# A change to a kernel

A Trainium2 kernel in raw Bass. Each change is traced through the code before it is run; then its result is given, and at the end why.

## The inputs

From the reference program:

~~~python
D_MODEL = 2048
BATCH = 1
SEQ = 256
DEPTH = 2
N_MIXERS = 2
N_ATTN_LAYERS = (DEPTH + 1) // 2
N_CONV_LAYERS = DEPTH // 2
HEAD_DIM = 128
N_HEADS = D_MODEL // HEAD_DIM
N_KV_HEADS = 4
N_REP = N_HEADS // N_KV_HEADS
IDX_HEADS = 16
IDX_DIM = 64
TOPK_MAX = 256
Q_BLOCK = 128
CONV_WIDTH = 3
FFN_HIDDEN = int(math.ceil(8 * D_MODEL / 3 / 256) * 256)
ROPE_THETA = 10000.0
RMS_EPS = 1e-6
Q_COLS = N_HEADS * HEAD_DIM
KV_COLS = N_KV_HEADS * HEAD_DIM
QI_COLS = IDX_HEADS * IDX_DIM
ATTN_IN_COLS = Q_COLS + 2 * KV_COLS + QI_COLS + IDX_DIM + IDX_HEADS
ATTN_SPLITS = (Q_COLS, Q_COLS + KV_COLS, Q_COLS + 2 * KV_COLS,
               Q_COLS + 2 * KV_COLS + QI_COLS, Q_COLS + 2 * KV_COLS + QI_COLS + IDX_DIM)
kernel_name = "hybrid_dsa_shortconv_swiglu"
_drawn_inputs = setup_inputs
def setup_inputs(seed: int = 0) -> dict:
    key = jax.random.key(seed)
    ks = jax.random.split(key, 16)
    f32 = jnp.float32
    def w(k, shape, fan_in):
        return jax.random.normal(k, shape, f32) * (fan_in ** -0.5)
    def gain(k, shape):
        return 1.0 + 0.02 * jax.random.normal(k, shape, f32)
    na, nc = N_ATTN_LAYERS, N_CONV_LAYERS
    return {
        "x": jax.random.normal(ks[0], (BATCH, SEQ, D_MODEL), f32),
        "attn_norm": gain(ks[1], (na, D_MODEL)),
        "attn_w_in": w(ks[2], (na, D_MODEL, ATTN_IN_COLS), D_MODEL),
        "attn_q_norm": gain(ks[3], (na, HEAD_DIM)),
        "attn_k_norm": gain(ks[4], (na, HEAD_DIM)),
        "attn_w_out": w(ks[5], (na, N_HEADS * HEAD_DIM, D_MODEL), N_HEADS * HEAD_DIM),
        "conv_norm": gain(ks[6], (nc, D_MODEL)),
        "conv_w_in": w(ks[7], (nc, D_MODEL, 3 * D_MODEL), D_MODEL),
        "conv_w": w(ks[8], (nc, CONV_WIDTH, D_MODEL), CONV_WIDTH),
        "conv_w_out": w(ks[9], (nc, D_MODEL, D_MODEL), D_MODEL),
        "ffn_norm": gain(ks[10], (DEPTH, D_MODEL)),
        "ffn_w_gate": w(ks[11], (DEPTH, D_MODEL, FFN_HIDDEN), D_MODEL),
        "ffn_w_up": w(ks[12], (DEPTH, D_MODEL, FFN_HIDDEN), D_MODEL),
        "ffn_w_down": w(ks[13], (DEPTH, FFN_HIDDEN, D_MODEL), FFN_HIDDEN),
    }
def setup_inputs(seed=0):
    import zlib
    import numpy as np
    out = dict(_drawn_inputs(seed))
    spreads = {}
    factors = {'attn_q_norm': 8.0, 'attn_k_norm': 8.0, 'conv_norm': 2.828, 'ffn_norm': 3.277}
    for name, (base, spread) in spreads.items():
        noise = np.random.default_rng([zlib.crc32(name.encode()), seed]).standard_normal(out[name].shape)
        drawn = base * np.exp(spread * noise) if base else spread * noise
        out[name] = jnp.asarray(drawn.astype(out[name].dtype))
    for name, factor in factors.items():
        out[name] = (out[name] * factor).astype(out[name].dtype)
    return out
~~~

## The kernel

This version passes the check below. Parts that the changes do not touch are left out, as marked.

~~~python
from contextlib import ExitStack
import numpy as np
import concourse.bass as bass
from concourse import mybir
from concourse.alu_op_type import AluOpType as ALU
ACT = mybir.ActivationFunctionType
F32 = mybir.dt.float32
F32R = mybir.dt.float32r
AX_X = mybir.AxisListType.X
P = 128
TOK = 256
D = 2048
KT = D // P
HEADS, KV, REP, HD = 16, 4, 4, 128
# ... lines 15 to 22 left out
WIDE, NARROW = 512, 256
# ... lines 24 to 27 left out
FRONT = ((D + 2 * KV * HD + 12 * ID, 4 * ID + ID + IH), (D + 2 * KV * HD, 6 * ID), (D + 2 * KV * HD + 6 * ID, 6 * ID),
         (D, KV * HD), (D + KV * HD, KV * HD), *((g * REP * HD, REP * HD) for g in range(KV)))
KI_AT = 4 * ID
WI_AT = KI_AT + ID
K_BLOCK, V_BLOCK, Q_BLOCK = 3, 4, 5
# ... lines 33 to 50 left out
def trunk(nc, x, attn_w_in, attn_w_out, conv_w_in, conv_w_out, w_gate, w_up, w_down,
          gains, head_gains, conv_taps, tables_h, tables_i, ident, bounds, out):
    with ExitStack() as ctx:
        def sb(name, shape, dt=F32, stack=ctx):
            return stack.enter_context(nc.sbuf_tensor(name, shape, dt))
        def sem(name):
            return ctx.enter_context(nc.semaphore(name))
# ... lines 58 to 94 left out
        rows = sb("rows", [P, 2, WIDE], stack=part)
        tab_i = sb("tab_i", [P, 2, 2, ID], stack=part)
        tab_h = sb("tab_h", [P, 2, 2, HD], stack=part)
        hgain = sb("hgain", [P, 4, HD], stack=part)
        tab_q = sb("tab_q", [P, 2, 2, HD], stack=part)
        tab_k = sb("tab_k", [P, 2, 2, HD], stack=part)
# ... lines 101 to 106 left out
        k_ss = sb("k_ss", [P, 2, KV], stack=part)
        k_inv = sb("k_inv", [P, 2, KV], stack=part)
        kr = sb("kr", [P, KV, TOK], stack=part)
        v_rows = sb("v_rows", [P, 2, KV * HD], stack=part)
# ... lines 111 to 118 left out
        pt = sb("pt", [P, 1536], stack=part)
# ... lines 120 to 136 left out
        act_rows, gate_rows, b_rows, junk_rows = (by_rows(buf) for buf in (total, gated, b_part, square))
        scaled = total
        mixed = gated[:, 0:2, :].rearrange("p a (b t) -> p (a b) t", b=2)
        whole_hidden = total[:, 0:2, :]
        mixed_hidden = total[:, 2:4, :].rearrange("p a (b t) -> p (a b) t", b=2)
        sh = xs[:, KT // 2:, :].rearrange("p k (b t) -> p (k b) t", b=2)
# ... lines 143 to 151 stand in the diff
        in_small = sem("in_small")
        loaded = [sem(f"loaded{i}") for i in range(DEEP)]
        hi_done = sem("hi_done")
        lo_done = sem("lo_done")
        slot_used = sem("slot_used")
        const_set = sem("const_set")
# ... lines 158 to 180 left out
        ss_summed = sem("ss_summed")
        root_taken = sem("root_taken")
        rs_ready = sem("rs_ready")
        x_turned = sem("x_turned")
        x_low = sem("x_low")
        first_summed = sem("first_summed")
# ... lines 187 to 194 stand in the diff
        index_added = sem("index_added")
        wt_ready = sem("wt_ready")
        score_set = sem("score_set")
        score_made = sem("score_made")
        rel_done = sem("rel_done")
        score_step = sem("score_step")
        top_step = sem("top_step")
        mask_ready = sem("mask_ready")
        tab_made = sem("tab_made")
        k_squared = sem("k_squared")
        k_root = sem("k_root")
        k_inverse = sem("k_inverse")
        k_ready = sem("k_ready")
        k_turned = sem("k_turned")
# ... lines 209 to 212 left out
        q_turned = sem("q_turned")
# ... lines 214 to 249 left out
        def bcast(ap, tiles):
            return ap.unsqueeze(1).to_broadcast([P, tiles, ap.shape[1]])
        def per_tile(ap, width):
            return ap.unsqueeze(2).to_broadcast([P, ap.shape[1], width])
# ... lines 254 to 258 left out
        def merged(*steps):
            out = {}
            for part_steps in steps:
                for at, some in part_steps.items():
                    out[at] = out.get(at, []) + some
            return out
# ... lines 265 to 277 left out
        def rope_heads(b):
            return (KI_AT + ID if b == 0 else 6 * ID if b < K_BLOCK else WIDE), ID if b < K_BLOCK else HD
        def rope_table(b):
            return tab_i if b < K_BLOCK else tab_k if b == K_BLOCK else tab_q
        def rope_no(b):
            return b if b < V_BLOCK else b - 1
        def by_head(buf, b):
            cols, dim = rope_heads(b)
            return buf[:, :, 0:cols].rearrange("p a (h d) -> p a h d", d=dim)
        def per_head(tab, heads_of):
            return tab.unsqueeze(2).to_broadcast([P, 2, heads_of, tab.shape[2]])
        def at_slot(steps, b, count=FRONT_SLOTS):
# ... lines 290 to 331 left out
        def _(sp):
            def load(n, pos, rows_of, width):
                k = rows_of.shape[0] // P
                if not isinstance(n, int) or n >= DEEP:
                    sp.wait_ge(lo_done, n - (DEEP - (2 if pos % 2 == 0 else 1)))
                dst = stage[:, pos, 0:k * width].rearrange("p (k n) -> p k n", k=k)
                sp.dma_start(dst, rows_of.rearrange("(k p) n -> p k n", p=P)).then_inc(loaded[pos], 16)
# ... lines 339 to 341 left out
            def load_x(cols, arrived):
                sp.dma_start(res[:, :, cols], x[:, cols].rearrange("(a p) n -> p a n", p=P)).then_inc(arrived, 16)
# ... lines 344 to 346 left out
            sp.dma_start(mat.ap(), ident).then_inc(in_ident, 16)
# ... lines 348 to 394 left out
            for j in range(3):
                cols = slice(WIDE * j, WIDE * (j + 1))
                sp.wait_ge(out_ready, j + 1)
                sp.dma_start(out[:, cols].rearrange("(a p) n -> p a n", p=P), res[:, :, cols]).then_inc(stored, 16)
# ... lines 399 to 403 left out
        def _(pe):
            def stream_rows(n, banks, tiles, operand, ready=None, place=0, after=None, first_half=None):
                for s in range(tiles // 2):
                    pe.wait_ge(lo_done, n + s + 1)
                    slot = (place + s) % RING
                    for kk in range(2):
# ... lines 410 to 412 left out
                        cols = slice(kk * WIDE, (kk + 1) * WIDE)
                        for a in range(2):
                            bank = ps[:, banks[a], :]
                            hi = operand[:, k, a * P:(a + 1) * P]
                            lo = operand[:, k, TOK + a * P:TOK + (a + 1) * P]
                            pe.matmul(bank, hi, w_hi[:, slot, cols], start=k == 0, stop=False)
                            pe.matmul(bank, hi, w_lo[:, slot, cols], start=False, stop=False)
                            mm = pe.matmul(bank, lo, w_hi[:, slot, cols], start=False, stop=k == tiles - 1)
                            if first_half is not None and k == tiles - 1 and a == 0:
                                mm.then_inc(first_half, 1)
# ... lines 423 to 435 stand in the diff
                    x_low_done(pe, h - 4)
                for m in range(2):
                    for a in range(2):
                        at = TOK * m + P * a
                        col = 2 * P * h + P * m
                        mm = pe.transpose(ps[:, X_BANKS[h % 4], at:at + P], res[:, a, col:col + P], IDENT)
                mm.then_inc(res_turned if h % 2 else x_turned, 1)
            def turn_res(q, j):
# ... lines 444 to 448 left out
                elif j:
                    pe.wait_ge(x_scaled, 16 * (q // 2) + 4 * j)
                elif q == 1:
                    pe.wait_ge(o_read, 2 * KV)
# ... lines 453 to 455 left out
            def front_slot(b, s):
                width = FRONT[b][1]
                slot = s % RING
                if s == 0 and b >= 2:
                    pe.wait_ge(front_taken, 2 * (b - 1))
# ... lines 461 to 463 left out
                for kk in range(2):
                    k = 2 * s + kk
                    cols = slice(kk * width, (kk + 1) * width)
                    for a in range(2):
                        bank = ps[:, FRONT_BANKS[b % 2][a], 0:width]
                        hi, lo = half(xs, k, a)
                        pe.matmul(bank, hi, w_hi[:, slot, cols], start=k == 0, stop=False)
                        pe.matmul(bank, hi, w_lo[:, slot, cols], start=False, stop=False)
                        mm = pe.matmul(bank, lo, w_hi[:, slot, cols], start=False, stop=k == KT - 1)
                mm.then_inc(slot_used, 1)
            def index_turn(b):
                if b == 0:
                    pe.wait_ge(index_added, 1)
                else:
                    pe.wait_ge(front_roped, b + 1)
                    pe.wait_ge(rel_done, b)
                for m in range(3):
                    for a in range(2):
                        at = TOK * (m % 2) + P * a
                        mm = pe.transpose(ps[:, 6 + m // 2, at:at + P], roped[:, a, P * m:P * (m + 1)], IDENT)
                mm.then_inc(index_turned, 1)
            def score_heads(i):
                pe.wait_ge(index_copied, min(i + 1, 3))
                if i:
                    pe.wait_ge(rel_done, i)
                for h, (b, tile, odd) in enumerate(SCORE_HEADS[i]):
                    half_of = slice(ID * odd, ID * odd + ID)
                    for a, (c0, c1) in enumerate(COLS):
                        mm = pe.matmul(ps[:, 4 + h, c0:c1], qir[half_of, b, tile, a * P:(a + 1) * P],
                                       qir[half_of, 0, 2, 0:c1 - c0], start=True, stop=True)
                mm.then_inc(score_made, 1)
            def turn_heads(done):
                for h in range(4):
                    for a in range(2):
                        at = TOK * (h % 2) + P * a
                        mm = pe.transpose(ps[:, 6 + h // 2, at:at + P], roped[:, a, HD * h:HD * (h + 1)], IDENT)
                mm.then_inc(done, 1)
            def turn_k():
                pe.wait_ge(k_ready, 1)
                pe.wait_ge(rel_done, 4)
                turn_heads(k_turned)
            def turn_q(p):
                pe.wait_ge(front_roped, rope_no(Q_BLOCK + p) + 1)
# ... lines 507 to 510 left out
                turn_heads(q_turned)
# ... lines 512 to 526 left out
            def outputs(p):
                pe.wait_ge(front_taken, 2 * V_BLOCK + 2)
                pe.wait_ge(pt_copied, 2 * p + 1)
                keys = [v_rows[:, a, HD * p:HD * (p + 1)] for a in range(2)]
                pe.matmul(ps[:, 4, :], keys[0], pt[:, 0:512], start=True, stop=True).then_inc(o_made, 1)
                pe.wait_ge(pt_copied, 2 * p + 2)
                later = heads(pt, 1)
# ... lines 534 to 539 left out
            def ao_slot(at):
                j, s = AO_SLOTS[at]
                if s == 0:
                    if j < 2:
                        pe.wait_ge(front_taken, 2 * (len(FRONT) - 1 + j))
# ... lines 545 to 549 left out
                for kk in range(2):
                    k = 2 * s + kk
                    cols = slice(kk * WIDE, (kk + 1) * WIDE)
                    for a in range(2):
                        bank = ps[:, ROW_BANKS[j % 2][a], :]
                        hi, lo = half(hs, k, a)
                        pe.matmul(bank, hi, w_hi[:, at % RING, cols], start=k == 0, stop=False)
# ... lines 557 to 563 stand in the diff
            for p in range(KV):
# ... lines 565 to 577 stand in the diff
            for at in range(len(AO_SLOTS)):
                ao_slot(at)
                for step in steps.get(at, ()):
                    step()
            def turn_hidden(blocks):
                pe.wait_ge(hid_made, 2 * blocks + 2)
# ... lines 584 to 601 left out
            def half_slot(slot, kk):
                cols = slice(kk * WIDE, (kk + 1) * WIDE)
                return w_hi[:, slot, cols], w_lo[:, slot, cols]
# ... lines 605 to 643 left out
            def evicted_of_down(layer, u, bank):
                if bank == P1:
                    pe.wait_ge(p1_taken, LAYER_UNITS * layer + BLOCKS + u + 1)
                elif bank in (P5, P6, P7):
# ... lines 648 to 654 left out
            def ffn(layer, first, q):
                def free_at_first(bank):
                    if bank in (P2, P4):
                        pe.wait_ge(res_added, 4 * q - 1)
                    elif bank in (P1, P5):
                        pe.wait_ge(res_added, 4 * q)
                    elif bank in (P6, P7):
                        pe.wait_ge(x_scaled, 16 * layer + 16)
                def body(i, first_time):
# ... lines 664 to 669 left out
                    for kp in range(KT // 2):
# ... lines 671 to 678 left out
                        else:
# ... lines 680 to 682 left out
                            elif kp == 1:
# ... lines 684 to 689 left out
            def down(layer, first):
                blocks = BLOCKS * (layer + 1)
                for u in range(2):
                    n = first + FT * u
                    def bank_free(bank):
# ... lines 695 to 698 left out
                        if bank in (P6, P7):
                            if u == 0:
                                pe.wait_ge(hidden_ready, blocks)
                            elif layer == 0:
# ... lines 703 to 705 left out
                    for j, (kp, side) in enumerate(DOWN_SLOTS):
# ... lines 707 to 709 left out
                        elif side == 0:
# ... lines 711 to 727 left out
            for i in range(CONV_UNITS):
                n = S_CV + 24 * i
                def bank_free(bank):
# ... lines 731 to 734 left out
                    elif bank in (P1, P5):
                        pe.wait_ge(y_done, i)
                    elif bank in (P6, P7):
# ... lines 738 to 740 left out
                for kp in range(KT // 2):
                    if i == 0 and kp % 2 == 0:
                        pe.wait_ge(xs_ready, 4 * 2 + kp // 2 + 1)
                    if kp in CONV_PAIRS[i]:
                        if i == 0:
                            pe.wait_ge(conv_mixed_ready, CONV_PAIRS[0].index(kp) + 1)
                        elif i == 1:
# ... lines 748 to 754 left out
                    elif kp == 0:
# ... lines 756 to 761 left out
            for j in range(4):
                if j == 0:
                    pe.wait_ge(evicted, conv_evicts(CONV_UNITS - 1) + EVICT_NO[P2])
                elif j == 1:
# ... lines 766 to 773 left out
        def _(act):
# ... lines 775 to 842 left out
                act.wait_ge(first_summed, 1)
                act.wait_ge(const_set, 2)
                nc.scalar.activation(root[:, 0, :], ssum[:, 0, :], ACT.Sqrt, bias=eps[:, 0:1],
                                     scale=1.0 / D).then_inc(first_root, 1)
            def evict(b):
                act.wait_ge(slot_used, FRONT_SLOTS * (b + 1))
# ... lines 849 to 856 stand in the diff
                                         ACT.Copy, scale=rs[:, 0, a:a + 1]).then_inc(front_taken, 1)
            def head_weights():
                act.wait_ge(front_taken, 2)
                nc.scalar.activation(wt[:, :, :], rows[:, :, WI_AT:WI_AT + IH], ACT.Copy,
                                     scale=IH ** -0.5 * ID ** -0.5).then_inc(wt_ready, 1)
            def index_copy(b):
                act.wait_ge(index_turned, b + 1)
                nc.scalar.activation(qir[:, b, :, :].rearrange("p m t -> p (m t)"),
                                     ps[:, 6:8, :].rearrange("p b c -> p (b c)")[:, 0:3 * TOK],
                                     ACT.Copy).then_inc(index_copied, 1)
            def relu(i):
                act.wait_ge(score_made, i + 1)
                act.wait_ge(score_set, 1)
                if i:
                    act.wait_ge(score_step, 8 * i)
                nc.scalar.activation(index_scores[:, :, :], ps[:, 4:8, 0:384], ACT.Relu).then_inc(rel_done, 1)
            def head_squares(b, sums_of, done):
                act.wait_ge(front_taken, 2 * b + 2)
                for a in range(2):
                    for h in range(4):
                        cols = slice(HD * h, HD * (h + 1))
                        nc.scalar.activation(squared[:, a, cols], rows[:, a, cols], ACT.Square,
                                             accum_out=sums_of[:, a, h:h + 1]).then_inc(done, 1)
            def k_squares():
                head_squares(K_BLOCK, k_ss, k_squared)
            def root_k():
                act.wait_ge(k_squared, 2 * KV)
                nc.scalar.activation(k_inv[:, :, :], k_ss[:, :, :], ACT.Sqrt, bias=eps[:, 0:1],
                                     scale=1.0 / HD).then_inc(k_root, 1)
            def copy_k():
                act.wait_ge(k_turned, 1)
                nc.scalar.activation(kr[:, :, :].rearrange("p h t -> p (h t)"),
                                     ps[:, 6:8, :].rearrange("p b c -> p (b c)"), ACT.Copy).then_inc(kr_ready, 1)
            def q_squares(p):
                head_squares(Q_BLOCK + p, q_ss, q_squared)
# ... lines 892 to 897 left out
            def copy_q(p):
                act.wait_ge(q_turned, p + 1)
# ... lines 900 to 909 left out
            def copy_pt(p):
                if p:
                    act.wait_ge(o_made, 2 * p)
                for a, (c0, c1) in enumerate(((0, 512), (512, 1536))):
                    act.wait_ge(pt_made, 2 * p + a + 1)
                    nc.scalar.activation(pt[:, c0:c1], ps_heads[:, c0:c1], ACT.Copy).then_inc(pt_copied, 1)
            def out_high(p):
                for a in range(2):
                    act.wait_ge(o_made, 2 * p + a + 1)
                    nc.scalar.activation(hs[:, 4 * p:4 * p + 4, a * P:(a + 1) * P],
                                         ps[:, 4 + a, :].rearrange("p (h q) -> p h q", h=4), ACT.Copy).then_inc(o_hi, 1)
            act.preload_act_table(ACT.Sqrt)
            act.dma_start(gain.ap(), gains).then_inc(in_gain, 16)
            act.wait_ge(in_gain, 16)
# ... lines 924 to 930 stand in the diff
                     (5, 1): [copy_k], (5, 3): [lambda: evict(V_BLOCK)]}
            for p in range(KV):
                at = Q_BLOCK + 1 + p
                steps = merged(steps, {(at, 3): [lambda p=p: evict(Q_BLOCK + p)], (at, 4): [lambda p=p: q_squares(p)],
                                       (at, 5): [lambda p=p: root_q(p)], (at, 6): [lambda p=p: copy_q(p)],
                                       (at + 1, 0): [lambda p=p: exps(p, 0)], (at + 1, 1): [lambda p=p: exps(p, 1)],
# ... lines 937 to 945 left out
            def norm_steps(q, j):
                steps = {4: [lambda: res_square(q, j)], 6: [lambda: forms_high(q, j)]}
                forms = [lambda kp=kp: mixed_x_high(q, kp) for kp in MIXED_BY_CHUNK[j]]
                steps = merged(steps, {9 if j == 3 else 7: forms})
                return steps if j < 3 else merged(steps, {9: [lambda: take_root(q)]})
# ... lines 951 to 986 left out
            def ffn(layer, first, q):
# ... lines 988 to 1005 left out
                unit(0, merged(norm_steps(q, 3), {15: [lambda: act.wait_ge(rs_ready, q)]}))
# ... lines 1007 to 1010 left out
                return merged(unit_steps(last), {6: [lambda: hidden_high(BLOCKS * layer + last, last)]})
# ... lines 1012 to 1018 left out
            def down(layer, first, before):
# ... lines 1020 to 1024 left out
                unit_slots(first, FT, DN_PAIRS, count(0), merged(before, forms, {TAKE_SLOT: [take(0)]}))
                unit_slots(first + FT, FT, DN_PAIRS, count(1),
                           merged({TAKE_SLOT: [take(1)]}, {} if layer else two_norm_steps(0)))
                return merged(two_norm_steps(2), {9: [lambda: take_root(2)]})
# ... lines 1029 to 1062 left out
            def conv(before):
                forms = {at: [lambda s=s: conv_forms_high(s, CONV_FORMS[s])] for s, at in enumerate((8, 10, 22))}
                before = merged(before, {10: [lambda: act.wait_ge(rs_ready, 2)]}, forms)
                for i in range(CONV_UNITS):
# ... lines 1067 to 1069 left out
                    unit_slots(n, 24, CONV_PAIRS[i], conv_mixed(i),
                               merged(before, {16: [take], 18: [lambda i=i: c_scale(i)], 23: [lambda i=i: z_copy(i)]}))
                    before = b_steps(i)
                return before
            steps_between(S_AO, len(AO_SLOTS), merged(last_head_steps, *(moved(norm_steps(1, j), AO_NORM[j]) for j in range(3))))
# ... lines 1075 to 1081 left out
        def _(dve):
# ... lines 1083 to 1099 left out
            def x_low_step(h):
                dve.wait_ge(res_hi, 2 * h + 2)
                for m in range(2):
                    k = 2 * h + m
                    ins = nc.vector.scalar_tensor_tensor(
                        xs[:, k, TOK:], ps[:, X_BANKS[h % 4], TOK * m:TOK * (m + 1)], gain[:, 0, k:k + 1],
                        f32(xs[:, k, 0:TOK]), ALU.mult, ALU.subtract)
                ins.then_inc(xs_ready if h % 2 else x_low, 1)
            def first_sum():
                dve.wait_ge(res_squared, 4)
                nc.vector.tensor_reduce(ssum[:, 0, :], ss[:, 0, :, 0:2], AX_X, ALU.add).then_inc(first_summed, 1)
            def first_scale():
                dve.wait_ge(first_root, 1)
                nc.vector.reciprocal(rs[:, 0, :], root[:, 0, :]).then_inc(first_rs, 1)
            def res_low(q, j, bank=TURN_BANK):
                for m in range(4):
                    k = 4 * j + m
                    dve.wait_ge(res_hi, 8 * q + 4 * j + 2 * (m // 2) + 2)
                    ins = nc.vector.scalar_tensor_tensor(
                        xs[:, k, TOK:], ps[:, bank + m // 2, TOK * (m % 2):TOK * (m % 2 + 1)], gain[:, q, k:k + 1],
                        f32(xs[:, k, 0:TOK]), ALU.mult, ALU.subtract)
                ins.then_inc(xs_ready, 1)
            def forms_low(q, j):
                dve.wait_ge(x_hi, 4 * (q // 2) + j + 1)
                ins = tt(xs[:, 4 * j:4 * j + 4, TOK:], scaled[:, :, :], f32(xs[:, 4 * j:4 * j + 4, 0:TOK]), ALU.subtract)
                if j == 0:
                    ins.then_inc(xs_ready, 1)
            def mix_x(q, kp):
# ... lines 1128 to 1130 left out
                elif kp != MIXED_BY_CHUNK[j][0]:
# ... lines 1132 to 1136 left out
                tt(mixed[:, 0, :], a21, a22, ALU.add).then_inc(mixed_step, 1)
# ... lines 1138 to 1142 left out
            def mixed_x_low(q, kp):
# ... lines 1144 to 1146 left out
                ins = tt(sx[:, at, :, P:TOK], mixed, f32(sx[:, at, :, 0:P]), ALU.subtract)
                ins.then_inc(xs_ready if kp == MIXED_BY_CHUNK[j][-1] else mixed_read, 1)
                if j == 3:
                    dve.wait_ge(xs_ready, 4 * q + 4)
            def res_add(q, j, n_done):
# ... lines 1152 to 1154 left out
                tt(now, now, ps[:, b:b + 2, :], ALU.add).then_inc(res_added, 1)
            def ss_sum(q):
                dve.wait_ge(res_squared, 4 + 8 * q)
                nc.vector.tensor_reduce(ssum[:, q, :], ss[:, q, :, :], AX_X, ALU.add).then_inc(ss_summed, 1)
            def rs_step(q):
                dve.wait_ge(root_taken, q)
                nc.vector.reciprocal(rs[:, q, :], root[:, q, :]).then_inc(rs_ready, 1)
            def norm_steps(q, j, n_done):
                steps = {3: [lambda: res_add(q, j, n_done)], 6: [lambda: forms_low(q, j)]}
                for kp in MIXED_BY_CHUNK[j]:
                    at = 8 if j == 3 else 7 if kp != MIXED_BY_CHUNK[j][0] else 6
                    steps = merged(steps, {at: [lambda kp=kp: mix_x(q, kp)]},
                                   {9 if j == 3 else 7: [lambda kp=kp: mixed_x_low(q, kp)]})
                if j < 3:
                    return steps
                return merged(steps, {8: [lambda: ss_sum(q)], 10: [lambda: rs_step(q)]})
            def project(first, q, tiles, before):
                slots = tiles // 2
                for j in range(4):
# ... lines 1174 to 1206 stand in the diff
                dve.wait_ge(wt_ready, 1)
                dve.wait_ge(rel_done, i + 1)
                for h in range(4):
                    head = INDEX_HEADS[i][h]
                    for a, (c0, c1) in enumerate(COLS):
                        if i or h:
                            dve.wait_ge(score_step, 8 * i + 2 * h + a - 1)
                        else:
                            dve.wait_ge(score_set, 1)
                        nc.vector.scalar_tensor_tensor(score[:, c0:c1], index_scores[:, h, c0:c1],
                                                       wt[:, a, head:head + 1], score[:, c0:c1],
                                                       ALU.mult, ALU.add).then_inc(score_step, 1)
            def top(count):
                dve.wait_ge(top_step, count)
            def bound_scores():
                dve.wait_ge(score_step, 32)
                dve.wait_ge(in_small, 80)
# ... lines 1224 to 1232 left out
                                                TAKEN).then_inc(top_step, 1)
            def make_mask():
                top(TOPK // 2 + 1)
                nc.vector.tensor_scalar(mask[:, :], score[:, :], TAKEN, -DROP, ALU.is_equal,
                                        ALU.mult).then_inc(top_step, 1)
                top(TOPK // 2 + 2)
# ... lines 1239 to 1247 stand in the diff
                dve.wait_ge(q_inv, p + 1)
                dve.wait_ge(mask_ready, 1)
                if p:
                    dve.wait_ge(pt_made, 2 * p)
                else:
                    dve.wait_ge(score_step, 32)
                for a, (c0, c1) in enumerate(COLS):
                    dve.wait_ge(s_made, 2 * p + a + 1)
                    for h in range(REP):
                        nc.vector.scalar_tensor_tensor(prob[:, chunk(a, h)], ps_heads[:, chunk(a, h)],
                                                       q_rt[:, a, h:h + 1], mask[:, c0:c1],
                                                       ALU.mult, ALU.add).then_inc(logit_ready, 1)
                    dve.wait_ge(logit_ready, 8 * p + 4 * a + 4)
                    nc.vector.tensor_reduce(peak[:, a, :], heads(prob, a), AX_X, ALU.max).then_inc(peak_done, 1)
                    dve.wait_ge(peak_done, 2 * p + a + 1)
                    nc.vector.tensor_scalar(npeak[:, a, :], peak[:, a, :], -1.0, None, ALU.mult).then_inc(npeak_done, 1)
            def normalise(p, a):
                c0, c1 = COLS[a]
                dve.wait_ge(exp_done, 8 * p + 4 * a + 4)
                nc.vector.reciprocal(rden[:, a, :], den[:, a, :]).then_inc(rden_done, 1)
                dve.wait_ge(rden_done, 2 * p + a + 1)
                tt(heads(prob, a), heads(prob, a), per_tile(rden[:, a, :], c1 - c0), ALU.mult).then_inc(prob_ready, 1)
            def out_low(p):
                tiles = slice(4 * p, 4 * p + 4)
                for a in range(2):
# ... lines 1273 to 1289 stand in the diff
                for j in range(FRONT_SLOTS):
                    if b == 0:
                        x_low_step(j)
                    front_split(b, j)
                    for step in steps.get((b, j), ()):
                        step()
            last_head_steps = in_ao(steps)
            def take_mixed(unit, count, at):
                dve.wait_ge(t_used, 2 * count)
                dve.wait_ge(p1_taken, unit + 1)
                tt(act_rows[:, 0, :], ps[:, P6, :], gate_rows[:, 0, :], ALU.add).then_inc(evicted, 1)
                dve.wait_ge(evicted, at + 1)
                tt(gate_rows[:, 1, :], ps[:, P7, :], act_rows[:, 0, :], ALU.add).then_inc(evicted, 1)
# ... lines 1303 to 1305 left out
            def take_gate(at, n):
                dve.wait_ge(slot_used, n + KT - 1)
                dve.wait_ge(evicted, at + 3)
                tt(gate_rows, gate_rows, ps[:, P2:P4 + 1, :], ALU.add).then_inc(evicted, 1)
            def take_up(at, n):
                dve.wait_ge(slot_used, n + KT)
                dve.wait_ge(evicted, at + 4)
                tt(act_rows, act_rows, ps[:, P3:P8 + 1, :], ALU.add).then_inc(evicted, 1)
            def hid(units, q, at):
                dve.wait_ge(evicted, at + 6)
                for a in range(2):
                    dve.wait_ge(silu_done, 2 * units + a + 1)
                    nc.vector.scalar_tensor_tensor(act_rows[:, a, :], act_rows[:, a, :], rs[:, q, a:a + 1],
                                                   gate_rows[:, a, :], ALU.mult, ALU.mult).then_inc(hid_made, 1)
# ... lines 1320 to 1331 left out
            def mix_left(first, j, count):
                left = stage[:, stage_at(first + j), :].rearrange("p (k n) -> p k n", k=2)
                dve.wait_ge(t_step, 2 * count + 1)
                tt(t_raw[:, 0:2, :], left, bcast(t_raw[:, 2, :], 2), ALU.subtract).then_inc(t_step, 1)
# ... lines 1336 to 1356 left out
            def ffn(layer, first, q, before):
# ... lines 1358 to 1376 left out
                return merged(unit_steps(last), {6: [lambda: hidden_low(done + last, last)]})
            def mix_hidden(layer, s):
# ... lines 1379 to 1383 left out
                tt(whole_hidden, f32(hs[:, k1:k1 + 2, 0:TOK]), f32(hs[:, k1:k1 + 2, TOK:]), ALU.add).then_inc(whole_made, 1)
# ... lines 1385 to 1387 left out
                tt(mixed_hidden[:, 0, :], a21, a22, ALU.add).then_inc(hidden_step, 1)
# ... lines 1389 to 1399 left out
            def down(layer, first, before):
# ... lines 1401 to 1408 left out
                def add_rows(u):
                    dve.wait_ge(evicted, down_evicts(layer, u) + DOWN_EVICTS)
                    for side, rows in enumerate((gate_rows, act_rows)):
                        tt(columns(u, side), columns(u, side), rows, ALU.add).then_inc(rows_in, 1)
                def add_bank(u, side):
# ... lines 1414 to 1416 left out
                    tt(columns(u, side), columns(u, side), ps[:, b:b + 2, :], ALU.add).then_inc(part_done, 1)
# ... lines 1418 to 1423 left out
                forms = merged({at: [lambda s=s: mix_hidden(layer, s)] for s, at in enumerate(FORM_SLOTS)},
                               {at + 1: [lambda s=s: mixed_hidden_low(layer, s)] for s, at in enumerate(FORM_SLOTS)})
                unit_slots(first, FT, DN_PAIRS, done, merged(before, forms, takes(0)))
                unit_slots(first + FT, FT, DN_PAIRS, done + DN_MIXED,
                           merged(adds(0), {} if layer else norm(0), takes(1)))
                if layer == 0:
                    return merged(adds(1), norm(2), {8: [lambda: ss_sum(2)], 10: [lambda: rs_step(2)]})
                add_bank(1, 0)
                for a, b in enumerate((P3, P8)):
# ... lines 1433 to 1437 left out
                    tt(columns(1, 1)[:, a, :], columns(1, 1)[:, a, :], ps[:, b, :], ALU.add).then_inc(out_ready, 1)
            def z_mult(i):
                dve.wait_ge(c_taken, 2 * i + 2)
                dve.wait_ge(evicted, conv_evicts(i) + 6)
                for a in range(2):
                    nc.vector.scalar_tensor_tensor(act_rows[:, a, :], act_rows[:, a, :], rs[:, 2, a:a + 1],
                                                   gate_rows[:, a, :], ALU.mult, ALU.mult).then_inc(z_made, 1)
            def mix_conv(s, kp):
# ... lines 1446 to 1452 left out
                tt(whole_hidden, f32(xs[:, k1:k1 + 2, 0:TOK]), f32(xs[:, k1:k1 + 2, TOK:]), ALU.add).then_inc(conv_whole, 1)
# ... lines 1454 to 1456 left out
                tt(mixed_hidden[:, 0, :], a21, a22, ALU.add).then_inc(conv_step, 1)
# ... lines 1458 to 1466 left out
            def conv_taps(i, t):
# ... lines 1468 to 1470 left out
                for m in range(4):
                    tap = taps[:, t, 4 * i + m:4 * i + m + 1]
                    src = z[:, m, t:t + TOK]
                    if t == 0:
                        ins = nc.vector.tensor_scalar(ytap[:, m, :], src, tap, None, ALU.mult)
                    else:
                        dve.wait_ge(tap_step, 12 * i + 4 * t + m - 3)
                        ins = nc.vector.scalar_tensor_tensor(ytap[:, m, :], src, tap, ytap[:, m, :],
                                                             ALU.mult, ALU.add)
                    ins.then_inc(tap_step, 1)
            def conv_gate(i):
# ... lines 1482 to 1485 left out
                tt(y_full[:, :, :], ytap[:, :, :],
                   ps[:, TURN_BANK:TURN_BANK + 2, :].rearrange("p b (m t) -> p (b m) t", m=2),
                   ALU.mult).then_inc(y_done, 1)
# ... lines 1489 to 1497 left out
            def conv(before):
                forms = merged({at: [lambda s=s: mix_conv(s, CONV_FORMS[s])] for s, at in enumerate((7, 9, 21))},
                               {at: [lambda s=s: conv_forms_low(s, CONV_FORMS[s])] for s, at in enumerate((8, 10, 22))})
                before = merged(before, {3: [set_zeros]}, forms)
                for i in range(CONV_UNITS):
# ... lines 1503 to 1509 left out
                    unit_slots(n, 24, CONV_PAIRS[i], conv_mixed(i),
                               merged(before, {16: [take], 17: [lambda n=n, at=at: take_up(at, n)],
# ... lines 1512 to 1517 left out
            steps_between(S_AO, len(AO_SLOTS), merged(last_head_steps, *(
# ... lines 1519 to 1524 left out
            before = ffn(1, S_GU1, 3, before)
            down(1, S_DN1, before)
        @block.gpsimd
        def _(pool):
            pool.memset(eps[:, 0:1], EPS).then_inc(const_set, 1)
            pool.memset(eps[:, 1:2], EPS * HD).then_inc(const_set, 1)
# ... lines 1531 to 1573 stand in the diff
                    pool.wait_ge(u1_added, 16 * count)
                pool.wait_ge(loaded[at], landed(n + j, loop_slots, i))
                pool.dma_start(stage[:, at, 0:WIDE], b11, accum_op=ALU.add).then_inc(u1_added, 16)
            def ffn(layer, first):
                def unit(i):
                    for s, kp in enumerate(mixed_of(i)):
                        k1 = slice(2 * kp * P, (2 * kp + 1) * P)
# ... lines 1581 to 1601 left out
def shape_constants():
    pos = np.arange(TOK, dtype=np.float32)
    def table(dim):
        inv = np.float32(1.0) / np.float32(10000.0) ** (np.arange(0, dim, 2, dtype=np.float32) / np.float32(dim))
        angle = (pos[:, None] * inv[None, :]).astype(np.float32).astype(np.float64)
        cos, sin = np.cos(angle), np.sin(angle)
        both = np.stack([np.concatenate([cos, cos], axis=1), np.concatenate([-sin, sin], axis=1)])
        return np.ascontiguousarray(both.reshape(2, 2, P, dim).transpose(2, 0, 1, 3).astype(np.float32))
# ... lines 1610 to 1615 left out
    return table(HD), table(ID), np.eye(P, dtype=np.float32).reshape(P, 1, P), bounds
def kernel(x, attn_norm, attn_w_in, attn_q_norm, attn_k_norm, attn_w_out, conv_norm, conv_w_in, conv_w,
# ... lines 1618 to 1625 left out
    head_gains = np.stack([np.roll(np.asarray(g)[0], by) for g in (attn_q_norm, attn_k_norm) for by in (0, HD // 2)])
    arrays = {
# ... lines 1628 to 1632 left out
        "head_gains": np.broadcast_to(head_gains, (P, 4, HD)),
# ... lines 1634 to 1638 left out
    args = [nc.dram_tensor(k, v.shape, mybir.dt.from_np(v.dtype), kind="ExternalInput").ap() for k, v in arrays.items()]
# ... lines 1640 to 1643 left out
~~~

## The check

Each version is built for the chip and then run in the instruction-level simulator with its race detector on. The run must end, and the outputs must be finite and agree with the reference within bounds. A version can fail by a data race, a semaphore race, a deadlock, NaN or inf, wrong values, a read of memory that it has not written, or a refusal by the build. The simulator fills memory that was never written with NaN and refuses most reads of bytes that still belong to an earlier tile.

## Change 1, to the kernel above

~~~diff
--- before.py
+++ after.py
@@ -143,9 +143,11 @@
         def f32(ap):
             return ap.bitcast(F32)
         ps = ctx.enter_context(nc.psum_tensor("ps", [P, 8, 512], F32))
+        warm_rows = pt[:, 0:TOK].bitcast(F32R)
         swapped, roped, squared = (by_rows(buf) for buf in (cross, sums, square))
         ps_heads = ps[:, 4:7, :].rearrange("p b c -> p (b c)")
         IDENT = mat[:, 0, :]
+        warm_set = sem("warm_set")
         in_ident = sem("in_ident")
         in_x = [sem(f"in_x{j}") for j in range(5)]
         in_gain = sem("in_gain")
@@ -187,8 +189,7 @@
         first_root = sem("first_root")
         first_rs = sem("first_rs")
         front_taken = sem("front_taken")
-        front_swapped = sem("front_swapped")
-        front_cos = sem("front_cos")
+        front_turned = sem("front_turned")
         front_roped = sem("front_roped")
         index_turned = sem("index_turned")
         index_copied = sem("index_copied")
@@ -423,13 +424,16 @@
                     mm.then_inc(slot_used, 1)
                     for other in (after or {}).get(s, ()):
                         other()
-            pe.wait_ge(in_ident, 16)
+            pe.wait_ge(warm_set, 1)
             def turn_rows(rows, bank):
                 for m in range(4):
                     for a in range(2):
                         at = TOK * (m % 2) + P * a
                         mm = pe.transpose(ps[:, bank + m // 2, at:at + P], rows[:, a, m * P:(m + 1) * P], IDENT)
                 return mm
+            def warm(times):
+                for _ in range(times):
+                    pe.matmul(ps[:, 5, 0:TOK], warm_rows[:, 0:P], warm_rows, start=True, stop=True)
             def turn_x(h):
                 pe.wait_ge(in_x[h if h < 2 else h // 2 + 1], 16)
                 if h >= 4:
@@ -557,7 +561,7 @@
                         pe.matmul(bank, hi, w_lo[:, at % RING, cols], start=False, stop=False)
                         mm = pe.matmul(bank, lo, w_hi[:, at % RING, cols], start=False, stop=k == KT - 1)
                 mm.then_inc(slot_used, 1)
-            steps = {(1, 4): [lambda: index_turn(0)], (1, 6): [lambda: score_heads(0)],
+            steps = {(1, 6): [lambda: index_turn(0)], (2, 0): [lambda: score_heads(0)],
                      (2, 3): [lambda: index_turn(1)], (2, 5): [lambda: score_heads(1)],
                      (3, 3): [lambda: index_turn(2)], (3, 5): [lambda: score_heads(2)],
                      (3, 7): [lambda: score_heads(3)], (4, 5): [turn_k]}
@@ -565,13 +569,17 @@
                 at = Q_BLOCK + 1 + p
                 steps = merged(steps, {(at, 2): [lambda p=p: turn_q(p)], (at, 3): [lambda p=p: logits(p)],
                                        (at + 1, 0): [lambda p=p: turn_prob(p)], (at + 1, 1): [lambda p=p: outputs(p)]})
-            for h in range(3):
-                turn_x(h)
+            warm(14)
+            pe.wait_ge(in_ident, 16)
+            turn_x(0)
+            warm(6)
+            turn_x(1)
+            warm(8)
             for b in range(len(FRONT)):
                 for s in range(FRONT_SLOTS):
                     front_slot(b, s)
-                    if b == 0 and s + 3 < 8:
-                        turn_x(s + 3)
+                    if b == 0 and s + 2 < 8:
+                        turn_x(s + 2)
                     for step in steps.get((b, s), ()):
                         step()
             steps = merged(in_ao(steps), {AO_NORM[j] + 2: [lambda j=j: turn_res(1, j)] for j in range(3)})
@@ -849,8 +857,7 @@
                 if b == 0:
                     act.wait_ge(first_rs, 1)
                 elif b != V_BLOCK:
-                    act.wait_ge(front_swapped, rope_no(b))
-                    act.wait_ge(front_cos, rope_no(b))
+                    act.wait_ge(front_turned, 3 * rope_no(b))
                 dst = v_rows if b == V_BLOCK else rows
                 for a in range(2):
                     nc.scalar.activation(dst[:, a, 0:FRONT[b][1]], ps[:, FRONT_BANKS[b % 2][a], 0:FRONT[b][1]],
@@ -924,7 +931,7 @@
             steps = {(1, 0): [lambda: x_square(0, 0)], (1, 1): [lambda: x_square(0, 1)],
                      (1, 2): [lambda: x_square(1, 0)], (1, 3): [lambda: x_square(1, 1)],
                      (1, 4): [first_root_step], (1, 5): [lambda: evict(0), head_weights],
-                     (2, 0): [lambda: index_copy(0)], (2, 2): [lambda: relu(0)], (2, 3): [lambda: evict(1)],
+                     (2, 2): [lambda: index_copy(0)], (2, 3): [lambda: evict(1)], (2, 4): [lambda: relu(0)],
                      (2, 7): [lambda: index_copy(1)], (3, 1): [lambda: relu(1)], (3, 3): [lambda: evict(2)],
                      (3, 7): [lambda: index_copy(2)], (4, 1): [lambda: relu(2)],
                      (4, 3): [lambda: evict(K_BLOCK)], (4, 4): [lambda: relu(3), k_squares], (4, 5): [root_k],
@@ -1174,33 +1181,46 @@
                     steps_between(first, slots, before, at=slots * j)
                     before = norm_steps(q, j, first + slots * (j + 1))
                 return before
-            def swap(b):
+            def rotate(b):
                 dve.wait_ge(front_taken, 2 * b + 2)
                 if b == 0:
                     dve.wait_ge(in_small, 80)
-                elif b == K_BLOCK:
+                elif b < V_BLOCK:
+                    dve.wait_ge(index_turned, b)
+                elif b == Q_BLOCK:
+                    dve.wait_ge(k_turned, 1)
+                else:
+                    dve.wait_ge(q_turned, b - Q_BLOCK)
+                if b == K_BLOCK:
                     dve.wait_ge(tab_made, 4)
-                if rope_no(b):
-                    dve.wait_ge(front_roped, rope_no(b))
-                if b == 1:
-                    dve.wait_ge(index_added, 1)
-                dim = rope_heads(b)[1]
-                src = by_head(rows, b)
-                dst = by_head(swapped, b)
-                sin = rope_table(b)[:, 1, :, :]
+                cols, dim = rope_heads(b)
+                no = rope_no(b)
+                src, dst = by_head(rows, b), by_head(swapped, b)
+                cos, sin = (rope_table(b)[:, i, :, :] for i in range(2))
+                tt(by_head(roped, b), src, per_head(cos, src.shape[2]), ALU.mult).then_inc(front_turned, 1)
                 for side in range(2):
                     to, of = (slice(dim // 2 * s, dim // 2 * (s + 1)) for s in (side, 1 - side))
-                    ins = tt(dst[:, :, :, to], src[:, :, :, of], per_head(sin[:, :, to], src.shape[2]), ALU.mult)
-                ins.then_inc(front_swapped, 1)
-            def index_add(b):
-                dve.wait_ge(front_cos, b + 1)
-                dve.wait_ge(front_swapped, b + 1)
-                cols = rope_heads(b)[0]
+                    tt(dst[:, :, :, to], src[:, :, :, of], per_head(sin[:, :, to], src.shape[2]),
+                       ALU.mult).then_inc(front_turned, 1)
+                dve.wait_ge(front_turned, 3 * no + 3)
                 tt(roped[:, :, 0:cols], roped[:, :, 0:cols], swapped[:, :, 0:cols], ALU.add).then_inc(front_roped, 1)
                 if b == 0:
                     dve.wait_ge(front_roped, 1)
                     nc.vector.tensor_copy(roped[:, :, KI_AT + ID:KI_AT + 2 * ID],
                                           roped[:, :, KI_AT:KI_AT + ID]).then_inc(index_added, 1)
+            def head_tables():
+                dve.wait_ge(in_small, 80)
+                for tab, at in ((tab_k, 2), (tab_q, 0)):
+                    for part_of in range(2):
+                        tt(tab[:, part_of, :, :], tab_h[:, part_of, :, :], bcast(hgain[:, at + part_of, :], 2),
+                           ALU.mult).then_inc(tab_made, 1)
+            def scale_k():
+                dve.wait_ge(k_root, 1)
+                nc.vector.reciprocal(k_inv[:, :, :], k_inv[:, :, :]).then_inc(k_inverse, 1)
+                dve.wait_ge(k_inverse, 1)
+                dve.wait_ge(front_roped, rope_no(K_BLOCK) + 1)
+                inverse = k_inv[:, :, :].unsqueeze(3).to_broadcast([P, 2, KV, HD])
+                tt(by_head(roped, K_BLOCK), by_head(roped, K_BLOCK), inverse, ALU.mult).then_inc(k_ready, 1)
             def set_score():
                 nc.vector.memset(score[:, :], 0.0).then_inc(score_set, 1)
             def add_scores(i):
@@ -1239,9 +1259,6 @@
                 nc.vector.tensor_scalar(mask[:, :], mask[:, :], DROP, None, ALU.add).then_inc(top_step, 1)
                 top(TOPK // 2 + 3)
                 tt(mask[:, :], mask[:, :], bound[:, 1, :], ALU.min).then_inc(mask_ready, 1)
-            def invert_k():
-                dve.wait_ge(k_root, 1)
-                nc.vector.reciprocal(k_inv[:, :, :], k_inv[:, :, :]).then_inc(k_inverse, 1)
             def logit(p):
                 dve.wait_ge(q_root, p + 1)
                 nc.vector.reciprocal(q_rt[:, :, :], q_rt[:, :, :]).then_inc(q_inv, 1)
@@ -1273,17 +1290,18 @@
                     dve.wait_ge(o_hi, 2 * p + a + 1)
                     tt(hs[:, tiles, TOK + a * P:TOK + (a + 1) * P], ps[:, 4 + a, :].rearrange("p (h q) -> p h q", h=4),
                        f32(hs[:, tiles, a * P:(a + 1) * P]), ALU.subtract).then_inc(o_read, 1)
+            nc.vector.memset(warm_rows, 0.0).then_inc(warm_set, 1)
             dve.wait_ge(in_gain, 16)
-            steps = {(1, 0): [set_score], (1, 3): [first_sum], (1, 4): [first_scale], (1, 5): [lambda: swap(0)],
-                     (1, 7): [lambda: index_add(0)], (2, 2): [lambda: add_scores(0)], (2, 3): [lambda: swap(1)],
-                     (2, 5): [lambda: index_add(1)], (3, 1): [lambda: add_scores(1)], (3, 3): [lambda: swap(2)],
-                     (3, 5): [lambda: index_add(2)], (4, 1): [lambda: add_scores(2)], (4, 3): [lambda: swap(K_BLOCK)],
-                     (4, 4): [lambda: add_scores(3), bound_scores], (4, 5): [invert_k],
+            steps = {(1, 0): [set_score], (1, 3): [first_sum], (1, 4): [first_scale], (1, 5): [lambda: rotate(0)],
+                     (2, 1): [head_tables], (2, 3): [lambda: rotate(1)], (2, 4): [lambda: add_scores(0)],
+                     (3, 1): [lambda: add_scores(1)], (3, 3): [lambda: rotate(2)],
+                     (4, 1): [lambda: add_scores(2)], (4, 3): [lambda: rotate(K_BLOCK)],
+                     (4, 4): [lambda: add_scores(3), bound_scores], (4, 5): [scale_k],
                      (4, 7): [lambda: top_rounds((0,))]}
             steps = merged(steps, {(5, j): [lambda j=j: top_rounds((j + 1,))] for j in range(7)}, {(5, 7): [make_mask]})
             for p in range(KV):
                 at = Q_BLOCK + 1 + p
-                steps = merged(steps, {(at, 3): [lambda p=p: swap(Q_BLOCK + p)], (at, 7): [lambda p=p: logit(p)],
+                steps = merged(steps, {(at, 3): [lambda p=p: rotate(Q_BLOCK + p)], (at, 7): [lambda p=p: logit(p)],
                                        (at + 1, 1): [lambda p=p: normalise(p, 0)],
                                        (at + 1, 2): [lambda p=p: normalise(p, 1)], (at + 1, 5): [lambda p=p: out_low(p)]})
             for b in range(len(FRONT)):
@@ -1531,43 +1549,6 @@
             pool.wait_ge(in_x[4], 16)
             for dst, src in ((tab_i, tables_i), (tab_h, tables_h), (hgain, head_gains), (bound, bounds), (taps, conv_taps)):
                 pool.dma_start(dst.ap(), src).then_inc(in_small, 16)
-            pool.wait_ge(in_small, 80)
-            def head_tables(tab, at):
-                for part_of in range(2):
-                    nc.gpsimd.tensor_tensor(tab[:, part_of, :, :], tab_h[:, part_of, :, :],
-                                            bcast(hgain[:, at + part_of, :], 2), ALU.mult).then_inc(tab_made, 1)
-            def cos(b):
-                pool.wait_ge(front_taken, 2 * b + 2)
-                if b == 0:
-                    pass
-                elif b < V_BLOCK:
-                    pool.wait_ge(index_turned, b)
-                elif b == Q_BLOCK:
-                    pool.wait_ge(k_turned, 1)
-                else:
-                    pool.wait_ge(q_turned, b - Q_BLOCK)
-                src = by_head(rows, b)
-                nc.gpsimd.tensor_tensor(by_head(roped, b), src, per_head(rope_table(b)[:, 0, :, :], src.shape[2]),
-                                        ALU.mult).then_inc(front_cos, 1)
-            def head_add(b):
-                pool.wait_ge(front_cos, rope_no(b) + 1)
-                pool.wait_ge(front_swapped, rope_no(b) + 1)
-                nc.gpsimd.tensor_tensor(roped, roped, swapped, ALU.add).then_inc(front_roped, 1)
-            cos(0)
-            head_tables(tab_k, 2)
-            head_tables(tab_q, 0)
-            cos(1)
-            cos(2)
-            pool.wait_ge(tab_made, 4)
-            cos(K_BLOCK)
-            head_add(K_BLOCK)
-            pool.wait_ge(k_inverse, 1)
-            pool.wait_ge(front_roped, rope_no(K_BLOCK) + 1)
-            inverse = k_inv[:, :, :].unsqueeze(3).to_broadcast([P, 2, KV, HD])
-            nc.gpsimd.tensor_tensor(by_head(roped, K_BLOCK), by_head(roped, K_BLOCK), inverse, ALU.mult).then_inc(k_ready, 1)
-            for p in range(KV):
-                cos(Q_BLOCK + p)
-                head_add(Q_BLOCK + p)
             def add_b11(n, j, loop_slots, i, b11, count):
                 at = stage_at(n + j)
                 if not isinstance(count, int) or count:
~~~

### Trace

1. The diff, hunk by hunk.
 - `warm_rows`, a float32r view of `pt[:, 0:256]`; semaphore `warm_set`.
 - `front_swapped` and `front_cos` give way to `front_turned`.
 - PE first waits on `warm_set` and gains `warm(times)`, which writes `ps[:, 5, 0:256]`.
 - PE steps: `index_turn(0)` (1,4) to (1,6), `score_heads(0)` (1,6) to (2,0).
 - PE start: warm(14), `in_ident`, `turn_x(0)`, warm(6), `turn_x(1)`, warm(8); the `turn_x` lead drops from 3 to 2.
 - `evict` waits on `front_turned`.
 - ACT steps: `index_copy(0)` to (2,2), `relu(0)` to (2,4).
 - DVE: `rotate`, `head_tables`, `scale_k` replace `swap`, `index_add`, `invert_k`; a memset of `warm_rows`; new step table.
 - Pool loses `cos`, `head_add`, `head_tables` and the K scaling.

2. Warm operands. Is `pt` written before PE reads it? DVE's first printed action of the step setup is `nc.vector.memset(warm_rows, 0.0).then_inc(warm_set, 1)`, and PE has `pe.wait_ge(warm_set, 1)` first. Stationary is [128,128], moving [128,256], output 256 fp32 columns or 1 KiB, inside one 2 KiB bank. Both operands are float32r and start at partition 0. The later writer of `pt` is ACT's `copy_pt(0)`, after `pt_made` 1, produced by PE long after the warm reads. The write is therefore ordered behind both memset and reads.

3. Warm bank. Could bank 5 hold a live `turn_x` result? `turn_x(0)` and `turn_x(1)` write `X_BANKS[0]` and `X_BANKS[1]`; warm(6) and warm(8) follow. The definition of `X_BANKS` is left out. `score_heads` uses banks 4 to 7 while front blocks run, so the front banks lie in 0 to 3; the order of `X_BANKS` is not printed. If its first two entries avoid 5, the next transposes into bank 5 are by PE itself, and the Trainium skill's PSUM page says matmuls complete in program order. This remains a residual risk, not a finding.

4. Identity and x transposes. `pe.wait_ge(in_ident, 16)` now precedes `turn_x(0)`, the first read of IDENT. Slot s consumes k = 2s, 2s+1, which is `turn_x(s)`. Slot 0 has `turn_x(0)`, slot 1 has `turn_x(1)`, slot 2 has `turn_x(2)`, issued after slot 0; the last, `turn_x(7)`, follows slot 5. DVE does `x_low_step(2)` after `front_split(0, 1)`, so slot 0's weights are already made. ACT's matching order is left out; if it keeps step with DVE, no cycle arises.

5. `front_turned` counts. Each `rotate` gives one cosine and two sine increments, three in all, then waits `3 * no + 3`. b=0: waits 3; `evict(1)` waits 3*1 = 3. b=2: total 9; `evict(3)` waits 9. K: total 12; `evict(5)` has `rope_no` 4 and waits 12. The last, b=8, has no=7, waits 24, having 8*3 increments. All three reads of `rows` are thus finished before each overwrite. One engine makes all increments.

6. Buffers in `rotate`. Can the cosine product overwrite `roped` while PE reads it? b=1 waits `index_turned` 1, b=2 waits 2, K waits 3, Q_BLOCK waits `k_turned` 1, b=6 waits `q_turned` 1, the last waits 3. Each is the PE read of the preceding contents. The removed wait on `front_roped` protected `swapped`: is the preceding sum finished? `index_turn(0)` waits `index_added`, whose copy follows a wait `front_roped` 1; `index_turn(b)` waits `front_roped` b+1; `turn_k` waits `k_ready`, behind `front_roped` 4; `turn_q` waits its own count. The protection arrives through PE.

7. Tables and K scaling. `head_tables` waits `in_small` 80, then makes 4 increments of `tab_made` at (2,1); `rotate(K_BLOCK)` at (4,3) waits 4, covering `tab_q` too. `scale_k` waits `k_root` 1, its own `k_inverse` 1, and `front_roped` 4. `k_ready` still has one increment, for `turn_k`. Operands are [P,2,4,128] in SBUF starting at partition 0, legal for VectorE; Pool's removal needs no PSUM reasoning.

8. Deadlock at the moved steps. PE after (1,6) waits `index_added`; DVE gives it at (1,5), after ACT's `evict(0)` at (1,5), which needs `slot_used` 8 and `first_rs` from DVE (1,4). PE after (2,0), 17 slots used, waits `index_copied` 1 from ACT at (2,2), two slots ahead. Formerly PE (1,6) waited on ACT (2,0), also two slots ahead, so the ring demand is equal.

9. Continuing. `relu(0)` at (2,4) waits `score_made` 1 from (2,0). PE after (2,3) waits `front_roped` 2 from DVE (2,3) and `rel_done` 1 from ACT (2,4), one ahead. ACT's `evict(1)` at (2,3) needs `slot_used` 16 and `front_turned` 3, both earlier. DVE's `add_scores(0)` at (2,4) waits `rel_done` 1, reached once PE passes (2,0). `relu(1)` at (3,1) waits `score_step` 8, given at DVE (2,4). No cycle.

10. Middle and end. `rotate(2)` at (3,3) waits `front_taken` 6 from ACT (3,3), which needs 6 turns, present since (2,3). `scale_k` at (4,5) waits ACT's `root_k` at (4,5); PE's `turn_k` after slot (4,5) waits both. For Q, PE `turn_q` at (at,2) needs DVE (at,3), one slot ahead, and `rotate` there needs `k_turned` for Q_BLOCK and `q_turned` from the block before for the later ones. These close.

11. Removed Pool waits. Does Pool now start its accumulating DMA too early? `add_b11` waits `loaded[at]` for the particular load, which is an absolute count; running ahead only parks Pool there. The left-out lines after it are unchanged. `in_small` is still waited for on DVE before every printed use of the tables.

12. Weighing. The rotary rewrite has matching counts and ordered buffers, and the shifted steps leave no printed cycle. The riskiest new access is the warm write into bank 5 after `turn_x(0)` and `turn_x(1)`; later PE writes there are closed by PE order, but the `X_BANKS` line is left out. A collision there would show as a race. The printed lines favour a pass.

Verdict before the run: it passes the check (chance of passing: 75 in 100).

### Result

The version was refused by the build.

~~~text
AssertionError: memset: ap has dtype dt.float32r, which MEMSET cannot write (the compiler back end fails NEFF generation with NCC_IXCG864, an ISA check); memset a float32 bitcast of the access pattern instead, ap.bitcast(dt.float32), which fills it with the constant's float32 bits (a float32r matmul truncates the low 12 mantissa bits of whatever the tile holds)
  line 1622, in kernel: trunk(nc, *args, out)
  line 1088, in trunk: @block.vector
  line 1293, in _: nc.vector.memset(warm_rows, 0.0).then_inc(warm_set, 1)
~~~

## Trying a fix

The message refuses the `memset` at line 1293, because its access pattern has dtype float32r, which MEMSET cannot write. That dtype comes from the added line `warm_rows = pt[:, 0:TOK].bitcast(F32R)`: `pt` is float32, and the view serves as both operands of `pe.matmul` in `warm`. The added line `nc.vector.memset(warm_rows, 0.0).then_inc(warm_set, 1)` passes the same view as an output, and the build stops there. A repair can fill the same bytes, columns 0 to 255 of `pt`, through a float32 pattern and still give `warm_set` its increment. The printed helper `f32(ap)` makes that bitcast. Changing the view itself would change the warm matmuls, so the call is the better place. The other printed memsets, of `score` and `eps`, do not go through this view.

~~~diff
--- before.py
+++ after.py
@@ -1291,5 +1291,5 @@
                     tt(hs[:, tiles, TOK + a * P:TOK + (a + 1) * P], ps[:, 4 + a, :].rearrange("p (h q) -> p h q", h=4),
                        f32(hs[:, tiles, a * P:(a + 1) * P]), ALU.subtract).then_inc(o_read, 1)
-            nc.vector.memset(warm_rows, 0.0).then_inc(warm_set, 1)
+            nc.vector.memset(f32(warm_rows), 0.0).then_inc(warm_set, 1)
             dve.wait_ge(in_gain, 16)
             steps = {(1, 0): [set_score], (1, 3): [first_sum], (1, 4): [first_scale], (1, 5): [lambda: rotate(0)],
~~~

The memset now writes float32 zeros into the bytes that the float32r matmuls read, and zero survives any mantissa truncation. `warm_set` still counts one, so the order to PE is unchanged and no space is added. The patch brings no new count. What the refusal may have hidden is the warm write to bank 5 after `turn_x(1)`, since `X_BANKS` is left out; the rotary counts agree on paper. That leaves a pass likely, not certain. Chance of passing: 82 in 100.

The patched version was refused by the build.

~~~text
DOES NOT COMPILE: [INTERNAL_ERROR] [NCC_INLA001] Unhandled exception with message: === BIR verification failed ===
Reason: Instruction output is consumed by FP32r matmult I-1117 but is not rounded to FP32r
Instruction: I-8855
Opcode: Activation
Instruction Source: (Activation: I-8855)Source Kernel "kernel:"File "kernel.py",line 922
Output index: 0
Argument AP:
Access Pattern: [[1536,128],[1,512]]
Offset: 0
Memory Location: {pt}@SB<0,219904>(128x6144)#Internal DebugInfo: <pt||[128, 1536]>
[cut]
~~~

### A second try, on top of the first

The first fault is gone, and one that it hid now shows. The printed part of the message, which is cut, names `pt`, 512 columns from offset 0, written by the Activation at line 922, `nc.scalar.activation(pt[:, c0:c1], ps_heads[:, c0:c1], ACT.Copy)` in `copy_pt`. That output is float32, yet `warm_rows = pt[:, 0:TOK].bitcast(F32R)` makes bytes of it an operand of an FP32r matmul; the refusal stands although the copy runs long after `warm`. Rounding `pt` would change the attention values. The repair can use bytes whose other writers already round. `xs` is read through `f32(...)`, so it is likely float32r. Its tile `KT - 1` is filled only after `turn_x(7)`, behind every warm matmul, and no space is added.

~~~diff
--- before.py
+++ after.py
@@ -144,5 +144,5 @@
             return ap.bitcast(F32)
         ps = ctx.enter_context(nc.psum_tensor("ps", [P, 8, 512], F32))
-        warm_rows = pt[:, 0:TOK].bitcast(F32R)
+        warm_rows = xs[:, KT - 1, 0:TOK]
         swapped, roped, squared = (by_rows(buf) for buf in (cross, sums, square))
         ps_heads = ps[:, 4:7, :].rearrange("p b c -> p (b c)")
~~~

No float32 activation output feeds the warm matmuls any more. The real values of tile 15 come after `turn_x(7)`, which PE issues after all three `warm` calls, so both memset and reads are ordered before them, and `front_slot(0, 7)` reads them later. The risks are the left-out declaration of `xs`, a verifier that might also object to the float32 memset, and bank 5 against `X_BANKS`. These leave a pass likely. Chance of passing: 77 in 100.

The patched version passed the check.

The run confirms both edits together; the patched version was not run on a chip. The patch cures the fault for the check and gives up no warm matmul. That `xs` is float32r, and that its last tile "is filled only after `turn_x(7)`", rest on left-out lines; the pass fits both. A separate tensor declared with `F32R`, at 1 KiB per partition, would also keep other writers off these bytes; that was not tried, and whether the space is free is not printed.

## Why change 1 failed

Two rules decide the case, and both come from the build's messages. MEMSET cannot write a float32r pattern, though it may fill the same bytes as float32. The back end also requires an instruction output that a float32r matmul consumes to be rounded to float32r, though it did not refuse the float32 memset of the patched version. It refused such an output although its write comes after the reads, so ordering alone does not satisfy it.

The kernel before the change kept clear of both. `pt` and `v_rows` take the default `dt=F32` of `sb`, and the printed matmul on them, in `outputs`, uses no float32r view. The printed memsets go through no float32r view either.

On a chip. The build refuses this version, so no program exists and nothing reaches a chip.

The trace in hindsight. Step 2 went wrong. It recorded "Both operands are float32r", but asked only about order and shape. It never asked whether MEMSET may write that dtype. It also named `copy_pt(0)` as the later writer and cleared it by order, without asking in which dtype that writer leaves the shared bytes. Step 12 then ranked the bank 5 write as the riskiest access.

The printed code held the clues: the bitcast to `F32R` in the first hunk, the default `dt=F32` of `sb` behind `pt`, and reads such as `f32(xs[:, k, 0:TOK])`, which should have raised the question of which instructions accept the float32r form.

The counts, such as `3 * no + 3` and the `front_roped` waits, recount correctly. The bank 5 concern of step 3 stayed open there; the patched version still writes `ps[:, 5, 0:TOK]` between the x transposes and passed the check.

To carry over. When a change introduces a float32r view, check the dtype of the writes separately from the matmul operands: MEMSET cannot write float32r but can fill a float32 bitcast, and a float32 output of another instruction can be refused as not rounded, as `copy_pt`'s was here, even when it is written after the matmul has read its operands.
